# A change to a kernel

A Trainium2 kernel in raw Bass. Each change is traced through the code before it is run; then its result is given, and at the end why.

## The inputs

From the reference program:

~~~python
D_MODEL = 1024
BATCH = 1
SEQ = 1024
DEPTH = 2
GRID_W = 64
HEAD_DIM = 64
N_BRANCH = 4
BRANCH_W = 256
Q_BLOCK = 128
ROPE_THETA = 10000.0
EPS = 1e-6
NEG_INF = -1e30
MLA_HEADS = 4
MLA_Q_LORA = 256
MLA_KV_LORA = 128
MLA_NOPE = 64
MLA_ROPE = 32
MLA_V = 64
GQA_HEADS = 4
GQA_KV_HEADS = 2
DIL_PATTERNS = ((128, 1), (512, 4), (2048, 16))
DIL_GROUPS = 3
DIL_HEADS = 4
WIN_HEADS = 4
WIN_KV_HEADS = 2
WIN_HALF = 128
WIN_BLOCK = 128
T5_BUCKETS = 32
T5_MAX_DIST = 1024
T5_HEADS = DIL_GROUPS * DIL_HEADS + WIN_HEADS
IN_WIDTHS = (
    MLA_Q_LORA, MLA_KV_LORA, MLA_ROPE,
    GQA_HEADS * HEAD_DIM, GQA_KV_HEADS * HEAD_DIM, GQA_KV_HEADS * HEAD_DIM,
    DIL_GROUPS * DIL_HEADS * HEAD_DIM, DIL_GROUPS * DIL_HEADS * HEAD_DIM, DIL_GROUPS * DIL_HEADS * HEAD_DIM,
    WIN_HEADS * HEAD_DIM, WIN_KV_HEADS * HEAD_DIM, WIN_KV_HEADS * HEAD_DIM,
    N_BRANCH * BRANCH_W,
    N_BRANCH * D_MODEL,
)
IN_WIDTH = sum(IN_WIDTHS)
_drawn_inputs = setup_inputs
def setup_inputs(seed: int = 0) -> dict:
    key = jax.random.key(seed)
    ks = jax.random.split(key, 16)
    f32 = jnp.float32
    def nrm(k, shape, scale):
        return jax.random.normal(k, shape, f32) * scale
    def gain(k, shape):
        return 1.0 + 0.05 * jax.random.normal(k, shape, f32)
    return {
        "x": nrm(ks[0], (BATCH, SEQ, D_MODEL), 1.0),
        "norm_g": gain(ks[1], (DEPTH, D_MODEL)),
        "w_in": nrm(ks[2], (DEPTH, D_MODEL, IN_WIDTH), D_MODEL ** -0.5),
        "mla_q_norm_g": gain(ks[3], (DEPTH, MLA_Q_LORA)),
        "mla_kv_norm_g": gain(ks[4], (DEPTH, MLA_KV_LORA)),
        "w_mla_q_up": nrm(ks[5], (DEPTH, MLA_Q_LORA, MLA_HEADS * (MLA_NOPE + MLA_ROPE)), MLA_Q_LORA ** -0.5),
        "w_mla_kv_up": nrm(ks[6], (DEPTH, MLA_KV_LORA, MLA_HEADS * (MLA_NOPE + MLA_V)), MLA_KV_LORA ** -0.5),
        "gqa_q_norm_g": gain(ks[7], (DEPTH, HEAD_DIM)),
        "gqa_k_norm_g": gain(ks[8], (DEPTH, HEAD_DIM)),
        "win_sink": nrm(ks[9], (DEPTH, WIN_HEADS), 0.5),
        "t5_table": nrm(ks[10], (T5_BUCKETS, T5_HEADS), 0.2),
        "w_branch": nrm(ks[11], (DEPTH, N_BRANCH, BRANCH_W, D_MODEL), BRANCH_W ** -0.5),
        "w_out": nrm(ks[12], (DEPTH, D_MODEL, D_MODEL), D_MODEL ** -0.5),
        "final_norm_g": gain(ks[13], (D_MODEL,)),
    }
def setup_inputs(seed=0):
    import zlib
    import numpy as np
    out = dict(_drawn_inputs(seed))
    spreads = {}
    factors = {'norm_g': 6.371,
     'mla_q_norm_g': 8.0,
     'mla_kv_norm_g': 8.0,
     'gqa_q_norm_g': 8.0,
     'gqa_k_norm_g': 8.0,
     'win_sink': 8.0,
     't5_table': 4.069}
    for name, (base, spread) in spreads.items():
        noise = np.random.default_rng([zlib.crc32(name.encode()), seed]).standard_normal(out[name].shape)
        drawn = base * np.exp(spread * noise) if base else spread * noise
        out[name] = jnp.asarray(drawn.astype(out[name].dtype))
    for name, factor in factors.items():
        out[name] = (out[name] * factor).astype(out[name].dtype)
    return out
~~~

## The kernel

This version passes the check below. Parts that the changes do not touch are left out, as marked.

~~~python
# ... lines 1 to 4 stand in the diff
F32 = mybir.dt.float32
F32R = mybir.dt.float32r
ALU = mybir.AluOpType
ACT = mybir.ActivationFunctionType
AX = mybir.AxisListType
P = 128
S = 1024
D = 1024
# ... lines 13 to 15 left out
HALF = 512
NB = 4
BW = 256
BC = BW // P
HD = 64
HEADS = 4
EPS = 1e-6
MASKED = 1e30
NOPE, ROPE = 64, 32
QA = NOPE + ROPE
# ... lines 26 to 87 left out
def build(nc, x, norm_g, w_in, q_norm_g, kv_norm_g, w_q_up, w_kv_up, gqa_q_g, gqa_k_g, win_sink,
          t5_table, w_branch, w_out, final_g, c_onehot, c_mask, c_rope_a, c_rope_b, c_ident,
          out):
    with ExitStack() as ctx:
# ... lines 92 to 141 left out
        ptsb = sb("ptsb", [P, 2, HALF])
# ... lines 143 to 146 left out
        aqT = aq_flat[:, :].rearrange("p (h s) -> p h s", h=HEADS)
# ... lines 148 to 159 left out
        A_RING = 4
# ... lines 161 to 164 left out
        ident = sb("ident", [P, P])
# ... lines 166 to 176 left out
        U_MAX = 32
# ... lines 178 to 224 left out
        ps = ctx.enter_context(nc.psum_tensor("ps", [P, 8, HALF], F32))
        def each_layer(name, n=DEPTH):
            return [sem(f"{name}_{i}") for i in range(n)]
# ... lines 228 to 267 left out
        ak_set = each_layer("ak_set")
# ... lines 269 to 276 left out
        pt_high = each_layer("pt_high")
        pair_ready = each_layer("pair_ready")
        pair_emptied = each_layer("pair_emptied")
        o_freed_dve = each_layer("o_freed_dve")
# ... lines 281 to 308 left out
        def tile(parts, branch=None, source="in", kk=None):
            tiles.append((source, parts, branch, kk))
# ... lines 311 to 323 stand in the diff
        def unit(q, k, bias, chunks, who, **more):
            s = len(units)
            w = 2 if bias is None else 1
            ring, size = (2, S) if bias is None else (4, HALF if "sink" in more else 2 * P)
            at, nk = more.get("seen", (0, k.shape[1]))
            bank = ps[:, s % 2 * w:(s % 2 + 1) * w, :].rearrange("p b n -> p (b n)")
            u = dict(q=q, k=k, bias=bias, chunks=chunks, who=who, groups=[], ring=ring, nk=nk,
                     product_at=bank[:, 0:k.shape[1]], logits=bank[:, at:at + nk],
# ... lines 332 to 339 stand in the diff
            u["o_count"] = o_counts[who]
            units.append(u)
            return len(units) - 1
# ... lines 343 to 345 left out
        for n in range(NB):
# ... lines 347 to 349 left out
            def gate_tiles(n):
                return [tile([(GATE_OFF + n * BW + c * P, P, 0)]) for c in range(BC)]
# ... lines 352 to 356 left out
            if n == 0:
                t = []
                u0 = len(units)
                for st, h, e in ((a, b, c) for a in range(0, ST, 2) for b in range(HEADS) for c in range(2)):
                    ring = aq_ring[len(units) // 2 % A_RING]
# ... lines 362 to 375 left out
            elif n == 2:
                for g, r in enumerate(STRIDES):
                    L = S // r
                    table_g = bias_mid if g == 1 else biasb
                    for hp in range(2):
# ... lines 381 to 389 left out
                        for i in range(8):
                            for e in range(2):
                                cols = slice(e * HD, (e + 1) * HD)
                                fresh = None
                                if L == P:
                                    k0, nk, b0 = i * P, P, 0
                                    at, p0 = min(k0, S - 2 * P), 0
                                    chunks = [(P, 0, cv[hp][:, i, cols])]
                                else:
# ... lines 399 to 402 left out
                                    at, p0 = c * L + first, lo - first
                                    chunks = [(P, x, cv[hp][:, place[(c, first + x)], cols]) for x in (0, P)]
# ... lines 405 to 449 left out
        def emptied_in(j, part=PART):
            return (FILL_MMS * (j + 1) - 1) // part + 1
        def plan_values(p):
            w = p["windows"]
            for rows in (P, 64):
                part = [i for i in range(len(w)) if w[i][2] == rows]
# ... lines 456 to 472 left out
        def dense_steps(b):
            u0, u1 = b["span"]
            def begun(s):
                return u0 <= s < u1
            def paired(s):
                return u0 <= s < u1 and s % 2 == 1
            def tiles_of(s):
                count, more = divmod(s + 1 - u0, HEADS)
                return range(count - 1, count) if begun(s) and more == 0 else range(0)
            for s in range(u0, u1 + 6):
                yield s, begun, paired, tiles_of
        LATER = (1, 0)
# ... lines 485 to 494 left out
            return units[2 * pair]["st"] == ST - 2
# ... lines 496 to 507 stand in the diff
            if n == 0:
                b["prep"] = {}
                for s in range(ST + 3):
                    if s < ST:
                        b["prep"]["cq", s] = tgroup("dve")
                    if 0 <= s - 3:
                        b["prep"]["q", s - 3] = tgroup("act")
                        b["prep"]["k", s - 3] = tgroup("dve")
# ... lines 516 to 582 left out
        def inc(ins, signal, n=1):
            ins.then_inc(signal, n)
# ... lines 585 to 614 left out
        def _(sp):
            x_given = x[0].rearrange("(t p) d -> t p d", p=P)
            for l in range(DEPTH):
# ... lines 618 to 698 left out
                sp.wait_ge(t_ready[l], units[branches[0]["span"][1] - 1]["groups"][-1][0] + 1)
# ... lines 700 to 747 left out
        def _(pe):
# ... lines 749 to 751 left out
            for l in range(DEPTH):
# ... lines 753 to 760 left out
                def by_channel(dst, t, half, ks=range(KC), act=None):
                    toks = slice(half * HALF, (half + 1) * HALF)
# ... lines 763 to 778 left out
                def one_product(dst, t, half, m, ks=range(KC), act=None):
                    i, form = divmod(m, 3)
                    k = ks[i]
                    toks = slice(half * HALF, (half + 1) * HALF)
# ... lines 783 to 796 left out
                def value_transposes(p, v):
                    g, idx, rows = p["v_groups"][v]
                    if v == 0:
# ... lines 800 to 806 stand in the diff
                def wait_operands(p):
                    if "g" not in p:
                        pe.wait_ge(t_freed_act[l], tgroups[p["v_groups"][-1][0]][1])
                    pe.wait_ge(*freed(l, p["fill"] + (3 if "g" in p else 5)))
                    pe.wait_ge(stack_twice[l], 4 * fill_copy[p["fill"] + 1][2])
                    if p is branches[2]["passes"][0]:
# ... lines 813 to 831 left out
                def tok_step(t, kk, st, bank, w):
                    toks = slice(st * P, (st + 1) * P)
                    dst = ps[:, bank, 0:w]
                    high, rest = (a[:, t % 2] for a in (wh2, wl2))
                    if l == 0 and t in tok_a[2:]:
                        high, rest = late_tok[kk - 2]
# ... lines 838 to 915 left out
                pg = 0
                def logits(s):
# ... lines 918 to 921 left out
                    for c in range(0, u["k"].shape[1], HALF):
# ... lines 923 to 925 left out
                        ins = pe.matmul(dst, u["q"], u["k_rest"][:, c:c + w], start=False, stop=q_rest is None)
                        if q_rest is not None:
                            ins = pe.matmul(dst, q_rest, u["k"][:, c:c + w], start=False, stop=True)
                    inc(ins, lg_ready[l])
                def transposes(s):
                    pe.wait_ge(exp_done[l], s + 1)
# ... lines 932 to 938 stand in the diff
                    nonlocal pg
                    u = units[s]
                    if s - 2 >= u0:
                        v = units[s - 2]
                        pe.wait_ge(o_freed_dve[l] if v["who"] == "dve" else o_freed_act[l], v["o_count"])
                    n, total = 0, len(u["chunks"])
                    for g, chunks in u["groups"]:
                        who, count = tgroups[g]
                        pe.wait_ge(t_freed_dve[l] if who == "dve" else t_freed_act[l], count)
                        for i, (m, _, v) in enumerate(chunks):
                            ins = pe.matmul(u["o"], ptsb[0:m, pg % 2, i * P:(i + 1) * P], v,
# ... lines 950 to 962 left out
                def transposes_part(s, part):
                    if s < b_u0:
                        pe.wait_ge((first_scaled, second_scaled)[part][l], s + 1)
                    else:
                        pe.wait_ge(exp_done[l], s + 1)
# ... lines 968 to 974 stand in the diff
                    u0, u1 = b["span"]
                    y = iter(b["y"])
                    later = LATER[b["n"]]
                    for s, begun, paired, tiles_of in dense_steps(b):
                        for st in tiles_of(s - 6) if not later else []:
                            pe.wait_ge(o_freed_dve[l], units[s - 6]["o_count"])
                            y_transposes(next(y), yn[:, st % 2, :])
                        if begun(s):
# ... lines 983 to 987 left out
                        if not later and paired(s - 4):
# ... lines 989 to 993 left out
                        if begun(s - 2 - later):
                            transposes_part(s - 2 - later, 1)
                        if paired(s - 3 - later):
                            u = units[s - 3 - later]
                            if begun(s - 7 - later):
                                pe.wait_ge(o_freed_dve[l], units[s - 7 - later]["o_count"])
                            pe.wait_ge(t_freed_dve[l], tgroups[u["groups"][-1][0]][1])
                            for j, (_, _, v) in enumerate(u["chunks"]):
                                for rest in range(2):
                                    ins = pe.matmul(u["product"], v, pair_probs((s - 3 - later) // 2, rest, j),
                                                    start=j == 0 and rest == 0, stop=j == ST - 1 and rest == 1)
                            inc(ins, pair_ready[l])
                        if begun(s - 1 - later):
                            transposes_part(s - 1 - later, 0)
# ... lines 1008 to 1015 left out
                    for v in units[u1 - 2:u1]:
                        pe.wait_ge(o_freed_dve[l], v["o_count"])
# ... lines 1018 to 1024 stand in the diff
                    if kk == 0:
                        pe.wait_ge(xl_set[l], st + 1)
# ... lines 1027 to 1029 left out
                for b in branches:
# ... lines 1031 to 1073 left out
                    if n == 0:
                        pe.wait_ge(upw_in, 32 * (l + 1))
                        for s in range(ST + 3):
# ... lines 1077 to 1079 left out
                            if s < ST:
                                g = b["prep"]["cq", s]
# ... lines 1082 to 1088 stand in the diff
                                i = s - 1
                                pe.wait_ge(t_freed_dve[l], tgroups[b["prep"]["cq", i]][1])
# ... lines 1091 to 1093 left out
                                for j in range(2):
                                    pe.matmul(ps[:, 6, 0:HEADS * QA], a_cqT[:, i % 2, j, :], wqup[:, j, :],
# ... lines 1096 to 1098 left out
                            if 0 <= s - 3:
                                i = s - 3
                                pe.wait_ge(rope_set[l], i + 1)
                                for what, src in (("q", a_qn), ("k", a_kn)):
# ... lines 1103 to 1109 stand in the diff
                        pe.wait_ge(v_rest[l], ST)
                    if n < 2:
                        if n == 0:
                            pe.wait_ge(t_freed_dve[l], tgroups[b["prep"]["k", ST - 1]][1])
                        else:
                            pe.wait_ge(t_freed_dve[l], tgroups[b["prep"][ST - 1][1]][1])
# ... lines 1116 to 1123 left out
                    ring = units[u0]["ring"]
                    lt, lv, ly = lags(u0)
                    keys_tile = branches[3]["passes"][0]["tiles"][:1]
                    if n >= 2:
                        for s in range(u0, u1 + ly):
# ... lines 1129 to 1137 left out
                            if u0 <= s - lv < u1:
                                if n == 2 and (s - lv - u0) % 16 == 0:
                                    pe.wait_ge(t_freed_act[l], tgroups[b["passes"][(s - lv - u0) // 16]["v_groups"][-1][0]][1])
# ... lines 1141 to 1161 left out
                            if n != 2 and u0 <= s - ly < u1 and units[s - ly]["head"] == HEADS - 1:
                                v = units[s - ly]
                                pe.wait_ge(o_freed_dve[l], v["o_count"])
# ... lines 1165 to 1167 left out
                        for v in units[u1 - 2:u1]:
                            pe.wait_ge(o_freed_dve[l] if v["who"] == "dve" else o_freed_act[l], v["o_count"])
# ... lines 1170 to 1177 left out
                    pe.wait_ge(t_freed_dve[l], tgroups[last_y][1])
# ... lines 1179 to 1183 left out
                    for i, t in enumerate(b["merge_tiles"]):
                        pe.wait_ge(w_split[l], t + 1)
                        for half in range(2):
# ... lines 1187 to 1198 left out
                            if n == 0 and i >= 4:
                                st = 2 * (i - 4) + half
                                pe.wait_ge(rope_set[l], ST + st + 1)
                                for g, heads in zip(branches[1]["prep"][st], (range(4), range(4, 6))):
# ... lines 1203 to 1209 stand in the diff
                        pe.wait_ge(mg_done[l], merged + (st - 3 if st < 4 else st - 7))
                    if st == 0:
                        pe.wait_ge(xl_set[l], ST + 2 * kk + 2)
                tok_product(out_tiles[:4], HALF, enter_out, out_ready[l])
                for st in range(ST):
                    bank = 4 + st % 4
                    pe.wait_ge(out_added[l], bank + 1 if st < 4 else ST + st - 3)
                    toks = slice(st * P, (st + 1) * P)
# ... lines 1218 to 1230 left out
        def _(act):
# ... lines 1232 to 1286 left out
            for l in range(DEPTH):
                def empty_group(g, dst, src, scale=1.0):
                    act.wait_ge(t_ready[l], g + 1)
                    inc(act.activation(dst, src, ACT.Copy, scale=scale), t_freed_act[l])
                pg = 0
                def exps(s, u0):
# ... lines 1293 to 1296 left out
                    if u["bias"] is None:
                        src = u["logits"]
                        back = 3 if "q_rest" in u else 2
                        if s - back >= u0:
                            act.wait_ge(t_ready[l], units[s - back]["groups"][-1][0] + 1)
# ... lines 1302 to 1313 left out
                def dilated_out(s):
# ... lines 1315 to 1320 left out
                    act.wait_ge(o_freed_act[l], u["o_count"])
# ... lines 1322 to 1332 left out
                def empty_fill(p, j, n):
# ... lines 1334 to 1337 left out
                    bank = ps[:, fill_bank[f], :]
                    if kind == "v":
                        inc(act.activation(vT[:, half * HALF:(half + 1) * HALF], bank, ACT.Copy), fill_freed[l])
                        return
                    place, seen = fill_tokens(p, half)
                    for e in range(2):
                        own = slice(e * HD, (e + 1) * HD)
                        high = stack_at(p, kind, j, e)[0]
                        inc(act.activation(place(high[own, :]), seen(bank[own, :]), ACT.Copy,
                                           scale=-SCALE if kind == "q" else 1.0), stack_high[l])
                def empty_values(p, v, n):
# ... lines 1349 to 1355 stand in the diff
                    else:
                        act.wait_ge(mg_ready[l], count + 1)
                    if count % 16 >= ring:
                        act.wait_ge(mg_done[l], count + 1 - ring)
                    inc(act.activation(dst, ps[:, bank, :], ACT.Sigmoid), sig_set[l])
# ... lines 1361 to 1371 left out
                def split_high(n, halves=range(2)):
                    for half in halves:
                        if n == 0:
                            act.wait_ge(pair_gated[l], (half + 1) * HEADS * 2)
                        else:
                            act.wait_ge(t_freed_dve[l], tgroups[branches[n]["y"][4 * half + 3]][1])
                        toks = slice(half * HALF, (half + 1) * HALF)
                        inc(act.activation(yh[:, :, toks], gs[:, :, toks], ACT.Copy), yh_set[l])
                merged = 0
                for b in branches:
# ... lines 1382 to 1402 left out
                    if n == 0:
                        for s in range(1, ST + 4):
# ... lines 1405 to 1407 left out
                            if s - 1 < ST:
# ... lines 1409 to 1413 left out
                                act.activation(a_qn[:, i % 2, 0:HEADS, :],
                                               ps[:, 6, 0:HEADS * QA].rearrange("p (h c) -> p h c", h=HEADS),
                                               ACT.Copy)
                                chain.add(act.activation(a_qn[:, i % 2, HEADS, NOPE:QA], arow[i][:, 3 * P:3 * P + ROPE],
                                                         ACT.Copy))
                                act.activation(a_kn[:, i % 2, :, 0:NOPE], heads[:, :, 0:NOPE], ACT.Copy)
                                chain.settle()
                                inc(act.activation(va[:, V_PLACE[i], :, 0:HD], heads[:, :, NOPE:], ACT.Copy), up_freed[l])
                            if 0 <= s - 3 < ST:
                                i = s - 3
                                if i == 0 and l:
                                    act.wait_ge(xres_stored[l], 16 * ST)
# ... lines 1426 to 1437 stand in the diff
                        def high_part(x, part):
# ... lines 1439 to 1445 stand in the diff
                                x, c = s - 2, (s - 2) % U_MAX
                                act.wait_ge(sums_set[l], x + 1)
                                some = units[x]["prob"][:, 0:HALF]
                                inc(act.activation(some, some, ACT.Copy, scale=rs[:, c:c + 1]), first_scaled[l])
                            if begun(s - 1):
                                exps(s - 1, u0)
                            if begun(s - 2 - later):
                                high_part(s - 2 - later, 1)
                            if paired(s - 3 - later):
                                u = units[s - 3 - later]
                                pair = (s - 3 - later) // 2
                                act.wait_ge(pair_ready[l], pair + 1)
                                if later:
                                    if pair >= 2:
                                        act.wait_ge(o_freed_dve[l], units[2 * pair - 3]["o_count"])
# ... lines 1461 to 1470 left out
                    if n >= 2:
                        for s in range(u0, u1 + lv):
# ... lines 1473 to 1487 left out
                            if u0 <= s - lt < u1:
                                for g, chunks in units[s - lt]["groups"]:
# ... lines 1490 to 1496 stand in the diff
                                    if i == emptied_in(j):
# ... lines 1498 to 1521 left out
                    for i in range(2 * KC):
# ... lines 1523 to 1528 left out
                        if n == 0 and i >= KC:
                            st = i - KC
                            for g, high in zip(branches[1]["prep"][st], (bq_stack, bk_stack[:, :, 0, :])):
# ... lines 1532 to 1538 stand in the diff
                    merged_high(k)
                rows_normed(l + 1)
        @block.vector
        def _(dve):
# ... lines 1543 to 1557 left out
            def row_rests(m, st):
                toks = slice(st * P, (st + 1) * P)
# ... lines 1560 to 1589 left out
            for s in range(2, ST):
# ... lines 1591 to 1594 left out
                if s == 4:
                    dve.wait_ge(ident_in, 16)
                    dve.tensor_tensor(fold[:, :], ident[:, 0:HD], ident[:, HD:2 * HD], ALU.add).then_inc(setup_done, 1)
            for l in range(DEPTH):
# ... lines 1599 to 1603 left out
                pg = 0
# ... lines 1605 to 1613 left out
                def maxima(s, u0):
# ... lines 1615 to 1626 left out
                    if s - u["ring"] >= u0:
                        dve.wait_ge(t_ready[l], units[s - u["ring"]]["groups"][-1][0] + 1)
                    nk, p0 = u["nk"], u.get("p0", 0)
                    if u.get("fresh"):
                        dve.memset(u["prob"][:, u["fresh"]], 0.0)
                    ins = dve.tensor_tensor_reduce(u["prob"][:, p0:p0 + nk], u["logits"][:, 0:nk], u["bias"], 1.0, 3.0e38,
                                                   ALU.add, ALU.min, mx[:, s % U_MAX:s % U_MAX + 1] if u.get("sink") else dst)
                    if u.get("sink"):
                        step(ins)
                        inc(dve.tensor_tensor(dst, mx[:, s % U_MAX:s % U_MAX + 1], nsink[:, u["head"]:u["head"] + 1], ALU.min), nm_set[l])
# ... lines 1637 to 1643 stand in the diff
                    step(dve.reciprocal(rs[:, c:c + 2], ssum[:, c:c + 2]))
                    dve.wait_ge(pv_done[l], values_done(s + 1))
                    inc(dve.tensor_tensor(dst, o, rs[:, c:c + 2].unsqueeze(2).to_broadcast([P, 2, HD]), ALU.mult),
                        o_freed_dve[l], 2)
                def sum_inverse(s):
                    c = s % U_MAX
                    dve.wait_ge(exp_done[l], s + 1)
                    inc(dve.reciprocal(rs[:, c:c + 1], ssum[:, c:c + 1]), sums_set[l])
                def pair_added(pair):
# ... lines 1653 to 1656 left out
                    inc(dve.tensor_tensor(yn[own, pair % 2, :], units[2 * pair]["product"][own, :],
                                          pair_out[own, pair % 2, :], ALU.add), o_freed_dve[l], 2)
                    if gated_last(pair):
                        dve.wait_ge(o_freed_dve[l], units[2 * pair + 1]["o_count"])
# ... lines 1661 to 1664 left out
                def outputs(s):
                    u = units[s]
                    dve.wait_ge(exp_done[l], s + 1)
                    if u.get("sink"):
                        i = s - branches[3]["passes"][0]["units"][0]
                        step(dve.tensor_tensor(ssum[:, s % U_MAX:s % U_MAX + 1], ssum[:, s % U_MAX:s % U_MAX + 1], esink[:, i:i + 1], ALU.add))
                    step(dve.reciprocal(rs[:, s % U_MAX:s % U_MAX + 1], ssum[:, s % U_MAX:s % U_MAX + 1]))
                    dve.wait_ge(pv_done[l], values_done(s))
                    h = u["head"]
                    inc(dve.tensor_scalar(yn[:, u["st"] % 2, h * HD:(h + 1) * HD], u["o"],
                                          rs[:, s % U_MAX:s % U_MAX + 1], None, ALU.mult), o_freed_dve[l])
                def gated(g, st):
# ... lines 1677 to 1683 stand in the diff
                    if st >= 1:
                        chain.settle()
# ... lines 1686 to 1696 left out
                def silu(b, j):
                    c, half = divmod(j, 2)
                    toks = slice(half * HALF, (half + 1) * HALF)
                    dve.wait_ge(silu_set[l], b["n"] * 2 * BC + j + 1)
                    inc(dve.tensor_tensor(gs[:, c, toks], ps[:, fill_bank[b["gate_fill"] + j], :], gs[:, c, toks],
                                          ALU.mult), silu_done[l])
                def stack_rests(p, f):
# ... lines 1704 to 1707 left out
                    _, count, _ = fill_copy[f]
                    place, seen = fill_tokens(p, half)
                    bank = ps[:, fill_bank[f], :]
                    base = STACKS_B + 2 * (count - 1)
                    for e in range(2):
                        own, other = slice(e * HD, (e + 1) * HD), slice((1 - e) * HD, (2 - e) * HD)
                        high, rest = stack_at(p, kind, j, e)
# ... lines 1715 to 1722 left out
                def merged_rest(k):
                    dve.wait_ge(xh_set[l], ST + k + 1)
                    high, rest = merged_parts[k]
# ... lines 1726 to 1737 left out
                for b in branches:
                    n = b["n"]
                    if n in (1, 3):
                        for j in range(2 * BC):
                            silu(b, j)
                    if n == 0:
                        for s in range(ST + 4):
                            if s + 1 < ST:
                                scale_latents(s + 1)
                            if s < ST:
                                g = b["prep"]["cq", s]
                                dve.wait_ge(t_ready[l], g + 1)
                                if s >= 2:
# ... lines 1751 to 1757 stand in the diff
                                    silu(b, j)
                            if 0 <= s - 2 < ST:
# ... lines 1760 to 1763 left out
                                chain.add(dve.tensor_tensor(
                                    a_cos, q5[:, :, NOPE:QA],
                                    rope_a[:, i, 0, :].unsqueeze(1).to_broadcast([P, 5, ROPE]), ALU.mult))
                                for x1 in range(2):
                                    at, of = 16 * x1, 16 * (1 - x1)
# ... lines 1769 to 1786 left out
                            if 0 <= s - 3 < ST:
                                i = s - 3
                                g = b["prep"]["k", i]
# ... lines 1790 to 1796 stand in the diff
                        dve.wait_ge(yh_set[l], 2 * n + half + 1)
                        inc(dve.tensor_tensor(yl[:, :, toks], gs[:, :, toks], yh[:, :, toks].bitcast(F32),
# ... lines 1799 to 1804 left out
                    def rest_part(x, part):
                        g = units[x]["groups"][part][0]
# ... lines 1807 to 1813 stand in the diff
                        if s == u1 + 5:
                            y_rests(n, 0)
                        for st in tiles_of(s - 6) if not later else []:
                            gated(next(y), st)
                        if begun(s):
                            maxima(s, u0)
                        if later and begun(s - 1):
                            sum_inverse(s - 1)
                        if paired(s - 5):
                            if later:
# ... lines 1824 to 1833 left out
                    if n >= 2:
                        for s in range(u0, u1 + ly):
# ... lines 1836 to 1841 left out
                            if u0 <= s - lt < u1:
                                for g, chunks in units[s - lt]["groups"]:
                                    if tgroups[g][0] == "dve":
                                        if pg >= 2:
                                            dve.wait_ge(pv_done[l], values_done(pg_unit[pg - 2]))
                                        dve.wait_ge(t_ready[l], g + 1)
                                        i = 0
                                        while i < len(chunks):
                                            m, k = chunks[i][0], i
# ... lines 1851 to 1857 stand in the diff
                            if n == 3 and s == u1 + ly - 1:
                                y_rests(n, 0)
                            if n != 2 and u0 <= s - ly < u1 and units[s - ly]["head"] == HEADS - 1:
                                gated(next(y), units[s - ly]["st"])
# ... lines 1862 to 1925 left out
                    for i in range(2 * KC):
# ... lines 1927 to 1942 left out
                        if n == 0 and c >= 4:
                            for st in (2 * (c - 4) + half,):
                                def heads(a):
                                    return a.rearrange("p (h c) -> p h c", h=6)
                                def part(a, x1):
                                    return a.rearrange("p (g x c) -> p g x c", x=2, c=16)[:, :, x1, :]
                                rows = heads(b_rows[st])
# ... lines 1950 to 1958 left out
                                for x1 in range(2):
                                    for a in range(2):
                                        at = a * 32 + x1 * 16
# ... lines 1962 to 1976 left out
                        if n == 0 and c >= 4:
                            st = i - KC
                            gq, gk = branches[1]["prep"][st]
# ... lines 1980 to 1990 stand in the diff
                for st in range(ST):
                    dst = acc_x[:, st, 0:HALF]
# ... lines 1993 to 2009 left out
        def _(pool):
# ... lines 2011 to 2014 left out
            for l in range(DEPTH):
                highs = 2 if l else 0
                ahead_tiles = branches[1]["merge_tiles"][:2] + branches[3]["merge_tiles"][:1]
                def split_ahead(t):
# ... lines 2019 to 2021 left out
                    raw, high, rest = (a[:, t % 2, :, 0:w] for a in (wraw2, wh2, wl2))
# ... lines 2023 to 2077 left out
                def queries(pair):
# ... lines 2079 to 2081 left out
                    pool.wait_ge(t_freed_act[l], tgroups[branches[0]["prep"]["q", st + 1]][1])
# ... lines 2083 to 2105 left out
                def first_attention_rows(weights):
                    for s, begun, paired, _ in dense_steps(branches[0]):
# ... lines 2108 to 2114 left out
                        if paired(s - 5) and not gated_last((s - 5) // 2):
                            pair = (s - 5) // 2
                            own = product_rows(pair)[0]
                            pool.wait_ge(o_freed_dve[l], units[s - 5]["o_count"])
# ... lines 2119 to 2157 left out
def kernel(**inputs):
# ... lines 2159 to 2163 left out
    for name, a in given + list(shape_constants().items()):
        arrays[f"in_{name}_dram"] = a
        args.append(nc.dram_tensor(f"in_{name}_dram", a.shape, mybir.dt.from_np(a.dtype), kind="ExternalInput").ap())
    args.append(nc.dram_tensor("out_0_dram", (1, S, D), F32, kind="ExternalOutput").ap())
# ... lines 2168 to 2170 left out
~~~

## The check

Each version is built for the chip and then run in the instruction-level simulator with its race detector on. The run must end, and the outputs must be finite and agree with the reference within bounds. A version can fail by a data race, a semaphore race, a deadlock, NaN or inf, wrong values, a read of memory that it has not written, or a refusal by the build. The simulator fills memory that was never written with NaN and refuses most reads of bytes that still belong to an earlier tile.

## Change 1, to the kernel above

~~~diff
--- before.py
+++ after.py
@@ -1,4 +1,5 @@
 from contextlib import ExitStack
+import itertools
 import numpy as np
 import concourse.bass as bass
 from concourse import mybir
@@ -311,13 +312,21 @@
             return len(tiles) - 1
         tgroups = []
         t_counts = {"dve": 0, "act": 0}
-        def tgroup(who):
+        tbanks, tbank_before, tbank_used = [], [], {}
+        def tgroup(who, bank=None):
+            g = len(tgroups)
+            bank = 4 + g % 2 if bank is None else bank
             t_counts[who] += 1
             tgroups.append((who, t_counts[who]))
-            return len(tgroups) - 1
+            tbanks.append(bank)
+            tbank_before.append(tbank_used.get(bank))
+            tbank_used[bank] = g
+            return g
+        def t_bank(g):
+            return tbanks[g]
         def wait_tbank(eng, g, l):
-            if g >= 2:
-                who, n = tgroups[g - 2]
+            if tbank_before[g] is not None:
+                who, n = tgroups[tbank_before[g]]
                 eng.wait_ge((t_freed_dve if who == "dve" else t_freed_act)[l], n)
         units = []
         o_counts = {"dve": 0, "act": 0}
@@ -332,8 +341,9 @@
                      prob=prob_flat[:, s % ring * size:(s % ring + 1) * size], **more)
             u["o"] = ps[:, 6 + s % 2, 0:HD]
             if bias is None:
-                u["product"] = ps[:, 6 + s // 2 % 2, 0:2 * P]
-                u["o"] = ps[:, 6 + s // 2 % 2, (s % 2 + 4) * HD:(s % 2 + 5) * HD]
+                at = s // 2 % 2 * 2 * P
+                u["product"] = ps[:, 6, at:at + 2 * P]
+                u["o"] = ps[:, 6, at + s % 2 * HD:at + (s % 2 + 1) * HD]
                 if "q_rest" in more:
                     u["prob"] = a_probs[s % 3]
             o_counts[who] += 1
@@ -496,12 +506,13 @@
         def plan_dense(b):
             y = []
             later = LATER[b["n"]]
+            ring = itertools.cycle((4, 5, 7))
             for s, begun, paired, tiles_of in dense_steps(b):
                 if not later:
-                    y += [tgroup("dve") for _ in tiles_of(s - 6)]
+                    y += [tgroup("dve", next(ring)) for _ in tiles_of(s - 6)]
                 for part, x in ((1, s - 2 - later), (0, s - 1 - later)):
                     if begun(x):
-                        units[x]["groups"].append((tgroup("dve"), units[x]["chunks"][4 * part:4 * part + 4]))
+                        units[x]["groups"].append((tgroup("dve", next(ring)), units[x]["chunks"][4 * part:4 * part + 4]))
             return y
         for b in branches:
             n = b["n"]
@@ -800,7 +811,7 @@
                         pe.wait_ge(*freed(l, p["fill"] + (5 if "g" in p else 7)))
                     wait_tbank(pe, g, l)
                     for i, wi in enumerate(idx):
-                        ins = pe.transpose(ps[0:rows, 4 + g % 2, i * P:(i + 1) * P],
+                        ins = pe.transpose(ps[0:rows, t_bank(g), i * P:(i + 1) * P],
                                            window_tokens(p["windows"][wi], STRIDES[p["g"]] if "g" in p else 1),
                                            ident[:, :])
                     inc(ins, t_ready[l])
@@ -932,7 +943,7 @@
                     for g, chunks in units[s]["groups"]:
                         wait_tbank(pe, g, l)
                         for i, (m, c0, _) in enumerate(chunks):
-                            ins = pe.transpose(ps[0:m, 4 + g % 2, i * P:(i + 1) * P],
+                            ins = pe.transpose(ps[0:m, t_bank(g), i * P:(i + 1) * P],
                                                units[s]["prob"][:, c0:c0 + m], ident[:, :])
                         inc(ins, t_ready[l])
                 def values(s, u0):
@@ -968,7 +979,7 @@
                     g, chunks = units[s]["groups"][part]
                     wait_tbank(pe, g, l)
                     for i, (m, c0, _) in enumerate(chunks):
-                        ins = pe.transpose(ps[0:m, 4 + g % 2, i * P:(i + 1) * P],
+                        ins = pe.transpose(ps[0:m, t_bank(g), i * P:(i + 1) * P],
                                            units[s]["prob"][:, c0:c0 + m], ident[:, :])
                     inc(ins, t_ready[l])
                 def dense_attention(b):
@@ -1018,7 +1029,7 @@
                 def y_transposes(g, y):
                     wait_tbank(pe, g, l)
                     for c in range(BC):
-                        ins = pe.transpose(ps[:, 4 + g % 2, c * P:(c + 1) * P], y[:, c * P:(c + 1) * P], ident[:, :])
+                        ins = pe.transpose(ps[:, t_bank(g), c * P:(c + 1) * P], y[:, c * P:(c + 1) * P], ident[:, :])
                     inc(ins, t_ready[l])
                 pe.wait_ge(xg_set[l], ST)
                 def enter_a(kk, st):
@@ -1082,7 +1093,7 @@
                                 pe.wait_ge(cq_set[l], s + 1)
                                 wait_tbank(pe, g, l)
                                 for j in range(3):
-                                    ins = pe.transpose(ps[:, 4 + g % 2, j * P:(j + 1) * P],
+                                    ins = pe.transpose(ps[:, t_bank(g), j * P:(j + 1) * P],
                                                        arow[s][:, j * P:(j + 1) * P], ident[:, :])
                                 inc(ins, t_ready[l])
                             if 0 <= s - 1 < ST:
@@ -1103,7 +1114,7 @@
                                     g = b["prep"][what, i]
                                     wait_tbank(pe, g, l)
                                     for h in range(HEADS):
-                                        ins = pe.transpose(ps[0:QA, 4 + g % 2, h * P:(h + 1) * P],
+                                        ins = pe.transpose(ps[0:QA, t_bank(g), h * P:(h + 1) * P],
                                                            src[:, i % 2, h, :], ident[:, :])
                                     inc(ins, t_ready[l])
                         pe.wait_ge(up_freed[l], ST)
@@ -1203,7 +1214,7 @@
                                     wait_tbank(pe, g, l)
                                     for j, h in enumerate(heads):
                                         twice = b_out[:, h, :, :].rearrange("p x c -> p (x c)")
-                                        ins = pe.transpose(ps[:, 4 + g % 2, j * P:(j + 1) * P], twice, ident[:, :])
+                                        ins = pe.transpose(ps[:, t_bank(g), j * P:(j + 1) * P], twice, ident[:, :])
                                     inc(ins, t_ready[l])
                 def enter_out(kk, st):
                     if kk == 0 and st not in (4, 5):
@@ -1349,7 +1360,7 @@
                     g, idx, rows = p["v_groups"][v]
                     dst = cv[p["hp"]] if n == 2 else bv
                     empty_group(g, dst[0:rows, idx[0]:idx[0] + len(idx), :],
-                                ps[0:rows, 4 + g % 2, 0:len(idx) * P].rearrange("p (t c) -> p t c", c=P))
+                                ps[0:rows, t_bank(g), 0:len(idx) * P].rearrange("p (t c) -> p t c", c=P))
                 def merge_gate(count, bank, dst, ring, ahead=0):
                     if ahead:
                         act.wait_ge(gates_ahead[l], ahead)
@@ -1426,12 +1437,12 @@
                                 heads_of = "p (h t) -> p h t"
                                 toks = slice(i * P, (i + 1) * P)
                                 g = b["prep"]["q", i]
-                                empty_group(g, aqT[0:QA, :, toks], ps[0:QA, 4 + g % 2, :].rearrange(heads_of, h=HEADS),
+                                empty_group(g, aqT[0:QA, :, toks], ps[0:QA, t_bank(g), :].rearrange(heads_of, h=HEADS),
                                             -SCALE_A)
                                 g = b["prep"]["k", i]
                                 act.wait_ge(t_ready[l], g + 1)
                                 inc(act.activation(ak_high[0:QA, :, toks],
-                                                   ps[0:QA, 4 + g % 2, :].rearrange(heads_of, h=HEADS), ACT.Copy), ak_set[l])
+                                                   ps[0:QA, t_bank(g), :].rearrange(heads_of, h=HEADS), ACT.Copy), ak_set[l])
                     u0, u1 = b["span"]
                     lt, lv, ly = lags(u0)
                     if n < 2:
@@ -1439,7 +1450,7 @@
                             g = units[x]["groups"][part][0]
                             act.wait_ge(t_ready[l], g + 1)
                             inc(act.activation(pt_slots[:, x % SLOTS, 0, 4 * part:4 * part + 4, :],
-                                               ps[:, 4 + g % 2, :].rearrange("p (j t) -> p j t", t=P), ACT.Copy), pt_high[l])
+                                               ps[:, t_bank(g), :].rearrange("p (j t) -> p j t", t=P), ACT.Copy), pt_high[l])
                         later = LATER[n]
                         for s, begun, paired, _ in dense_steps(b):
                             if later and begun(s - 2):
@@ -1490,7 +1501,7 @@
                                     if tgroups[g][0] == "act":
                                         if pg >= 2:
                                             act.wait_ge(pv_done[l], values_done(pg_unit[pg - 2]))
-                                        empty_group(g, ptsb[:, pg % 2, :], ps[:, 4 + g % 2, :])
+                                        empty_group(g, ptsb[:, pg % 2, :], ps[:, t_bank(g), :])
                                     pg += 1
                             if after:
                                 for j in range(2 * len(after["tiles"])):
@@ -1532,7 +1543,7 @@
                                 act.wait_ge(t_ready[l], g + 1)
                                 c = high.shape[1]
                                 inc(act.activation(high[:, :, st * P:(st + 1) * P],
-                                                   ps[:, 4 + g % 2, 0:c * P].rearrange("p (c t) -> p c t", c=c),
+                                                   ps[:, t_bank(g), 0:c * P].rearrange("p (c t) -> p c t", c=c),
                                                    ACT.Copy), stack_high[l])
                 act.wait_ge(gates_ahead[l], GATES_DONE)
                 for k in range(2, KC):
@@ -1637,7 +1648,7 @@
                     else:
                         inc(ins, nm_set[l])
                 def pair_outputs(s):
-                    c, u, o = s % U_MAX, units[s], ps[:, 6 + s // 2 % 2, 4 * HD:6 * HD].rearrange("p (e c) -> p e c", e=2)
+                    c, u, o = s % U_MAX, units[s], units[s]["product"][:, 0:2 * HD].rearrange("p (e c) -> p e c", e=2)
                     h = u["head"]
                     dst = yn[:, u["st"] % 2, h * HD:(h + 2) * HD].rearrange("p (e c) -> p e c", e=2)
                     dve.wait_ge(exp_done[l], s + 2)
@@ -1677,7 +1688,7 @@
                     toks = slice(st * P, (st + 1) * P)
                     dve.wait_ge(t_ready[l], g + 1)
                     inc(dve.tensor_tensor(gs[:, :, toks],
-                                          ps[:, 4 + g % 2, 0:BC * P].rearrange("p (c t) -> p c t", c=BC),
+                                          ps[:, t_bank(g), 0:BC * P].rearrange("p (c t) -> p c t", c=BC),
                                           gs[:, :, toks], ALU.mult), t_freed_dve[l])
                 for st in range(ST):
                     dve.wait_ge(tok_freed[l], st + 1)
@@ -1751,7 +1762,7 @@
                                     dve.wait_ge(up_ready[l], s - 1)
                                 inc(dve.tensor_tensor(
                                     a_cqT[:, s % 2, :, :],
-                                    ps[:, 4 + g % 2, 0:3 * P].rearrange("p (c t) -> p c t", c=3),
+                                    ps[:, t_bank(g), 0:3 * P].rearrange("p (c t) -> p c t", c=3),
                                     gcol[:, KC:KC + 3].unsqueeze(2).to_broadcast([P, 3, P]), ALU.mult), t_freed_dve[l])
                             for j in range(2 * BC):
                                 if s == emptied_in(j, PREP_PART):
@@ -1790,7 +1801,7 @@
                                 toks = slice(i * P, (i + 1) * P)
                                 dve.wait_ge(ak_set[l], i + 1)
                                 inc(dve.tensor_tensor(ak_rest[0:QA, :, toks],
-                                                      ps[0:QA, 4 + g % 2, :].rearrange("p (h t) -> p h t", h=HEADS),
+                                                      ps[0:QA, t_bank(g), :].rearrange("p (h t) -> p h t", h=HEADS),
                                                       ak_high[0:QA, :, toks].bitcast(F32), ALU.subtract), t_freed_dve[l])
                     def y_rests(n, half):
                         toks = slice(half * HALF, (half + 1) * HALF)
@@ -1807,7 +1818,7 @@
                         dve.wait_ge(pt_high[l], 2 * x + part + 1)
                         slot, some = x % SLOTS, slice(4 * part, 4 * part + 4)
                         inc(dve.tensor_tensor(pt_slots[:, slot, 1, some, :],
-                                              ps[:, 4 + g % 2, :].rearrange("p (j t) -> p j t", t=P),
+                                              ps[:, t_bank(g), :].rearrange("p (j t) -> p j t", t=P),
                                               pt_slots[:, slot, 0, some, :].bitcast(F32), ALU.subtract), t_freed_dve[l])
                     for s, begun, paired, tiles_of in dense_steps(b) if n < 2 else []:
                         later = LATER[n]
@@ -1851,7 +1862,7 @@
                                             while k < len(chunks) and chunks[k][0] == m:
                                                 k += 1
                                             ins = dve.tensor_copy(ptsb[0:m, pg % 2, i * P:k * P],
-                                                                  ps[0:m, 4 + g % 2, i * P:k * P])
+                                                                  ps[0:m, t_bank(g), i * P:k * P])
                                             i = k
                                         inc(ins, t_freed_dve[l])
                                     pg += 1
@@ -1980,11 +1991,11 @@
                             toks = slice(st * P, (st + 1) * P)
                             dve.wait_ge(stack_high[l], 2 * st + 1)
                             rest = bq_stack[HD:, :, toks]
-                            inc(dve.tensor_tensor(rest, ps[HD:, 4 + gq % 2, :].rearrange("p (c t) -> p c t", c=HEADS),
+                            inc(dve.tensor_tensor(rest, ps[HD:, t_bank(gq), :].rearrange("p (c t) -> p c t", c=HEADS),
                                                   rest.bitcast(F32), ALU.subtract), t_freed_dve[l])
                             dve.wait_ge(stack_high[l], 2 * st + 2)
                             inc(dve.tensor_tensor(bk_stack[:, :, 1, toks],
-                                                  ps[:, 4 + gk % 2, 0:2 * P].rearrange("p (c t) -> p c t", c=2),
+                                                  ps[:, t_bank(gk), 0:2 * P].rearrange("p (c t) -> p c t", c=2),
                                                   bk_stack[:, :, 0, toks].bitcast(F32), ALU.subtract), t_freed_dve[l])
                 for k in range(2, KC):
                     merged_rest(k)
~~~

### Trace

1. Hunks in order.
 - An `itertools` import is added.
 - `tgroup` takes a bank (default `4 + g % 2`) and records the previous user of that bank. `wait_tbank` waits for that user instead of group g-2.
 - `unit`: for dense units (`bias is None`), `product` moves from bank 6 or 7, columns 0:256, to bank 6, columns 0:256 or 256:512 by pair parity. `o` moves from columns 256:384 of that bank to the first 128 columns of the pair's own half.
 - `plan_dense`: dense transposes cycle through banks 4, 5, 7.
 - All `4 + g % 2` uses on PE, ACT and DVE become `t_bank(g)`.
 - `pair_outputs` reads `product[:, 0:2*HD]`.
 - No semaphore, wait or increment is added to the dense loop.

2. Does the new `wait_tbank` still guard each bank? Groups 0 and 1 get banks 4 and 5 with no predecessor. Group 2 finds group 0, as before. In the dense plan a group waits for the last user of its own bank, and `tbank_used` is filled in plan order. PE issues in that order too: y, then part 1 of `s - 2 - later`, then part 0 of `s - 1 - later`. `t_ready >= g + 1` therefore keeps its meaning. `t_freed_*` counts still come from `t_counts`, which the bank does not alter.

3. Do writer and reader agree on the bank? `transposes_part` writes `t_bank(g)`; `high_part` and `rest_part` read `t_bank(g)` for the same `units[x]["groups"][part][0]`. `y_transposes` and `gated` agree likewise, as do the prep, value and branch 1 pairs. The list is filled at build time, before the engine blocks read it.

4. Can the first dense group in bank 7 meet an older user? `tbank_before` is None for it, so `wait_tbank` adds nothing. Before branch 0's dense part, PE executes `pe.wait_ge(up_freed[l], ST)` and `pe.wait_ge(v_rest[l], ST)`, which together drain the up-projection banks. After a branch, `pe.wait_ge(t_freed_dve[l], tgroups[last_y][1])` precedes the merge. Merge bank use between branches, and the fill banks, stand in omitted lines; no fault is claimed there. In branch 2, `u["o"]` uses bank 7 again, after that last_y wait.

5. Could a deeper transpose ring overrun `pt_slots`? `high_part` overwrites a slot after `t_ready`. That increment follows PE's earlier product in program order, and the Trainium skill states that matmuls complete in program order. The extra bank does not move PE's program, so slot reuse is unaffected.

6. Does placing `o` over the product lose data? `o` is built on PE from ACT's copy of the product (branch 1, `not later and paired(s - 4)`; body omitted). The copy must be complete before PE can use it, so overwriting the pair's own columns has a natural order. Two accumulation groups in one bank are not interleaved either: a product's 16 matmuls are issued in one uninterrupted loop. A later `start` clears bits but not finished data.

7. Does sharing bank 6 between consecutive pairs stay ordered? The wait before a product is `if begun(s - 7 - later): pe.wait_ge(o_freed_dve[l], units[s - 7 - later]["o_count"])`. For unit x = s-3-later this names x-4, the pair two back. With alternating banks that covered the whole bank. Now the pair one back, x-2, has its results in bank 6 as well, in the other half, and is not named.

8. Branch 0 (later = 1): may another wait cover it?
 - The product of x is at PE step x+4, and that of x+2 at step x+6.
 - The latter also waits `t_freed_dve` for the part 1 group of x+2, whose transposes are at step x+5.
 - DVE's `paired(s - 5)` for x is at its step x+5. The printed order puts it ahead of the omitted lines, where the `rest_part` calls must lie.
 - If `rest_part` keeps the transposes' step, DVE finishes pair x's product read before the awaited increment. ACT's copy feeds `pair_out`, which that DVE add consumes.

 Branch 0 probably closes this way.

9. Branch 1 (later = 0), run by hand with u0 taken as 0 and x = 1.
 - Product of pair (0,1): PE step 4. `o`: step 5. `pair_outputs`, `paired(s - 5)`: DVE step 6.
 - Product of pair (2,3), x+2 = 3: PE step 6. `begun(-1)` is false, so there is no o_freed wait at all.
 - Its other wait is `t_freed_dve` for unit 3's part 1, transposed at PE step 5. With the same step on DVE this increment comes in step 5, before `pair_outputs` in step 6.

 So PE's write of bank 6 columns 256:512 is not held behind DVE's read of bank 6 columns 0:128.

10. Can a different wait in PE step 6 reach DVE step 6?
 - `transposes_part(4, 1)` waits `exp_done >= 5` and the group three back, unit 3's part 0, which was transposed at PE step 4.
 - `y_transposes` needs `tiles_of(0)`; 1 is not divisible by 4, so it is empty. In general tiles fall on odd steps and products on even ones.
 - The fixed waits in `logits(6)` are omitted. DVE's step 6 begins with `maxima(6)`, which needs `logits(6)`, so `logits(6)` cannot wait on `pair_outputs` of that step without a deadlock.

 The read therefore starts after `logits(6)`, about when PE reaches the product.

11. Middle trip, x = 9: the product of unit 11 at PE step 14 waits for unit 7's o_count and unit 11's part 1. Unit 9's `pair_outputs` is at DVE step 14. It is the same gap. At the next step the `o` of unit 11 is also written to bank 6; `y_transposes` guards only every second pair there. The last pair, at the drain, has no successor product.

12. Is the overlap harmful when columns differ? The Trainium skill says TensorE writing and VectorE reading one bank in the same quadrant at once raises PSUM_COLLISION even at disjoint columns, and asks for guards by bank. `o` spans all 128 partitions, so any product rows share a quadrant with it.

13. Weighing: the bank ring, the renaming and the `o` overlay hold on the printed lines. The certain gap is branch 1's bank 6, where the freeing wait is two pairs back. Two uncertainties remain: the omitted placement of `rest_part` on DVE (one step later would order the product), and whether the detector works by bank or only by bytes. The forecast is a PSUM bank conflict between PE's next-pair product and DVE's `pair_outputs`.

Verdict before the run: it fails with a data race (chance of passing: 36 in 100).

### Result

The version failed with a data race.

~~~text
PsumBankConflict: PSUM bank conflict (core 0): DVE READ(ps) and the earlier PE WRITE(ps) both use PSUM bank 6, partitions 0-31, and nothing orders them: the earlier instruction is PE instruction #2090 and engine DVE is only synchronized with PE instructions through #2070.
Prior Instruction I-3145 :  PE Matmult out=[dt.float32@ps_set+3328:[[4096, 128], [1, 256]]] in=[dt.float32r@pt_slots_set+3968:[[6144, 128], [2048, 2], [1, 128]], dt.float32r@pt_split_set+896:[[1024, 128], [1, 128]]] start_tensor_calc=False stop_tensor_calc=True tile_size=(128, 128) tile_position=(0, 0)  update:S[pair_ready_0]++1
Current Instruction I-21654 : DVE TensorTensor out=[dt.float32@rows_buf_set:[[1536, 128], [1, 128]]] in=[dt.float32@ps_set+3072:[[4096, 128], [1, 128]], dt.float32@rs_set:[[32, 128], [1, 2], [0, 64]]] op=AluOpType.mult  update:S[o_freed_dve_0]+=2
~~~

## Trying a fix

Step 9 found this: matmul I-3145 (`ps` 3328, bank 6 columns 256:512) is the next pair's product, and I-21654 is `pair_outputs` reading columns 0:128 from 3072. The product must wait for the pair one back, `s - 5 - later`, at the existing wait.

~~~diff
--- before.py
+++ after.py
@@ -1007,6 +1007,6 @@
                         if paired(s - 3 - later):
                             u = units[s - 3 - later]
-                            if begun(s - 7 - later):
-                                pe.wait_ge(o_freed_dve[l], units[s - 7 - later]["o_count"])
+                            if begun(s - 5 - later):
+                                pe.wait_ge(o_freed_dve[l], units[s - 5 - later]["o_count"])
                             pe.wait_ge(t_freed_dve[l], tgroups[u["groups"][-1][0]][1])
                             for j, (_, _, v) in enumerate(u["chunks"]):
~~~

Each product now follows DVE's last read of the previous pair, so product, ACT copy, `o` and DVE read form one chain on bank 6; the `o` overlay inherits it. The new risk is a deadlock, but DVE's step needs only `logits(s)` and the earlier `o`, both issued before the product. In branch 0 the read belongs to DVE's previous step. What remains is a hidden bank 7 conflict with left-out fill or merge lines, which seems less likely than a pass. Chance of passing: 83 in 100.

The patched version passed the check.

The run confirms that waiting one pair back orders bank 6 and brings no deadlock in the simulator; the patched version was not run on a chip. The patch cures the fault. It gives up the overlap of a product with the previous pair's read. Branch 0's share of the wait was not tested alone. "DVE's step needs only `logits(s)` and the earlier `o`" is false: `pair_outputs` also awaits `exp_done[l], s + 2`, where `s` is the pair's first unit and not the step. The ACT link in the chain is a guess at left-out lines, and the `o` link belongs to branch 1 alone.

## Why change 1 failed

The deciding rule is in the message and the Trainium skill's PSUM page: unordered engines may not share a bank and quadrant, even at disjoint columns. Before the change `6 + s // 2 % 2` put neighbouring pairs in different banks, so a wait two pairs back named the last user of the same bank. A chip overlapping the two would raise PSUM_COLLISION and could return wrong data.

The trace in hindsight. Steps 9, 10 and 12 decided it and hold: the missing `o_freed_dve` wait, the start after `logits(6)`, which fits #2070, and the rule by bank. The result settles both closing doubts: the detector goes by bank, and the unseen `rest_part` placement did not order the pair. Step 6 rested on an omitted body, step 5 on an unprinted slot count, and step 8's "probably closes" on where `rest_part` is called. The patched version waits on the pair one back in both branches, so branch 0 no longer rests on that guess, though the message, which stops in branch 1, reports no race in branch 0. Step 11's extra `o` gap closes with it, since that `o` follows its own product on PE.

To carry over. When PSUM buffers that alternated between two banks are packed into halves of one, recheck each freeing wait's distance against bank reuse: a wait that names the user two back does not cover the neighbour, which some wait must now order wherever two engines share a quadrant of the bank, even at disjoint columns.
